# A change to a kernel

A Trainium2 kernel in Tile for eight cores. Each change is traced through the code before it is run; then its result is given, and at the end why.

## The inputs

From the reference program:

~~~python
D_MODEL = 1024
BATCH = 1
SEQ = 256
DEPTH = 2
N_MIXERS = 2
N_ATTN_LAYERS = (DEPTH + 1) // 2
N_HGRN_LAYERS = DEPTH // 2
DILATED_GROUPS = ((128, 1), (512, 4), (2048, 16))
N_GROUPS = len(DILATED_GROUPS)
ATTN_HEADS = 8
ATTN_HEAD_DIM = D_MODEL // ATTN_HEADS
ATTN_WIDTH = ATTN_HEADS * ATTN_HEAD_DIM
NUM_BUCKETS = 32
MAX_DISTANCE = 2048
HGRN_HEADS = 8
HGRN_KDIM = 128
HGRN_VDIM = D_MODEL // HGRN_HEADS
HGRN_FWD = HGRN_HEADS * HGRN_KDIM
HGRN_CHUNK = 64
FFN_HIDDEN = ((8 * D_MODEL // 3 + 255) // 256) * 256
RMS_EPS = 1e-6
kernel_name = "hybrid_dilated_attn_hgrn2_swiglu_adaln"
_drawn_inputs = setup_float32
def setup_float32(seed: int = 0) -> dict:
    key = jax.random.key(0)
    ks = jax.random.split(key, 20)
    f32 = jnp.float32
    def nrm(k, shape, fan_in, mult=1.0):
        return jax.random.normal(k, shape, f32) * (mult * fan_in ** -0.5)
    def gain(k, shape):
        return 1.0 + 0.05 * jax.random.normal(k, shape, f32)
    return {
        "x": jax.random.normal(ks[0], (BATCH, SEQ, D_MODEL), f32),
        "c": jax.random.normal(ks[1], (BATCH, D_MODEL), f32),
        "rel_bias": 0.5 * jax.random.normal(ks[2], (NUM_BUCKETS, N_GROUPS * ATTN_HEADS), f32),
        "ada_w": nrm(ks[3], (DEPTH, D_MODEL, 6 * D_MODEL), D_MODEL, 0.5),
        "ada_b": 0.02 * jax.random.normal(ks[4], (DEPTH, 6 * D_MODEL), f32),
        "norm_mix": gain(ks[5], (DEPTH, D_MODEL)),
        "norm_ffn": gain(ks[6], (DEPTH, D_MODEL)),
        "attn_w_qkv": nrm(ks[7], (N_ATTN_LAYERS, D_MODEL, N_GROUPS * 3 * ATTN_WIDTH), D_MODEL),
        "attn_w_out": nrm(ks[8], (N_ATTN_LAYERS, ATTN_WIDTH, D_MODEL), ATTN_WIDTH),
        "attn_q_gain": gain(ks[9], (N_ATTN_LAYERS, N_GROUPS, ATTN_HEAD_DIM)),
        "attn_k_gain": gain(ks[10], (N_ATTN_LAYERS, N_GROUPS, ATTN_HEAD_DIM)),
        "hgrn_w_in": nrm(ks[11], (N_HGRN_LAYERS, D_MODEL, 2 * HGRN_FWD + 2 * D_MODEL), D_MODEL),
        "hgrn_w_out": nrm(ks[12], (N_HGRN_LAYERS, D_MODEL, D_MODEL), D_MODEL),
        "hgrn_gnorm": gain(ks[13], (N_HGRN_LAYERS, HGRN_VDIM)),
        "hgrn_lower_bounds": jax.random.normal(ks[14], (DEPTH, HGRN_FWD), f32),
        "ffn_w1": nrm(ks[15], (DEPTH, D_MODEL, FFN_HIDDEN), D_MODEL),
        "ffn_w3": nrm(ks[16], (DEPTH, D_MODEL, FFN_HIDDEN), D_MODEL),
        "ffn_w2": nrm(ks[17], (DEPTH, FFN_HIDDEN, D_MODEL), FFN_HIDDEN),
    }
def setup_float32(seed=0):
    import zlib
    import numpy as np
    out = dict(_drawn_inputs(seed))
    spreads = {}
    factors = {'norm_mix': 4.039,
     'attn_q_gain': 8.0,
     'attn_k_gain': 8.0,
     'hgrn_gnorm': 5.375,
     'hgrn_lower_bounds': 3.429,
     'norm_ffn': 3.932}
    for name, (base, spread) in spreads.items():
        noise = np.random.default_rng([zlib.crc32(name.encode()), seed]).standard_normal(out[name].shape)
        drawn = base * np.exp(spread * noise) if base else spread * noise
        out[name] = __import__('jax').numpy.asarray(drawn.astype(out[name].dtype))
    for name, factor in factors.items():
        out[name] = (out[name] * factor).astype(out[name].dtype)
    return out
def setup_inputs():
    return {k: jnp.asarray(v).astype(jnp.bfloat16) for k, v in setup_float32(0).items()}
~~~

## The kernel

This version passes the check below. Parts that the changes do not touch are left out, as marked.

~~~python
import numpy as np
import concourse.bass as bass
from concourse import mybir
BF = mybir.dt.bfloat16
FH = mybir.dt.float16
F32 = mybir.dt.float32
ACT = mybir.ActivationFunctionType
ALU = mybir.AluOpType
AX = mybir.AxisListType
CORES = ("core_a", "core_b", "hbm")
EPS = 1e-6
def input_shard_spec():
    return {
        "norm_ffn": (None, CORES),
        "hgrn_lower_bounds": (None, CORES),
        "attn_w_out": (None, None, CORES),
        "hgrn_w_out": (None, None, CORES),
        "ffn_w1": (None, None, CORES),
        "ffn_w3": (None, None, CORES),
        "ffn_w2": (None, None, CORES),
    }
def t5_bucket(n):
    n = np.asarray(n, dtype=np.int64)
    large = 16 + (np.log(np.maximum(n, 1) / 16) / np.log(2048 / 16) * 16).astype(np.int64)
    return np.where(n < 16, n, np.minimum(large, 31)).astype(np.int32)
def bias_onehot():
    oh = np.zeros((33, 3, 384), np.float32)
    for g, (window, dil) in enumerate(((128, 1), (512, 4), (2048, 16))):
        steps = window // dil
        buckets = t5_bucket(np.arange(steps + 1) * dil)
        for y in range(384):
            d = 255 - y
            if d >= 0 and d % dil == 0 and d // dil <= steps:
                oh[buckets[d // dil], g, y] = 1.0
            else:
                oh[32, g, y] = 1.0
    return oh
def level_masks():
    m = np.zeros((128, 6, 32), np.float32)
    s = np.arange(128)[:, None] % 32
    t = np.arange(32)[None, :]
    m[:, 0, :] = s == t
    for l in range(1, 6):
        h = 1 << (l - 1)
        m[:, l, :] = (s // (2 * h) == t // (2 * h)) & (s % (2 * h) < h) & (t % (2 * h) >= h)
    return m
def kernel(tc, ins, outs):
# ... lines 48 to 50 left out
    PE, V, S, G, SP = nc.tensor, nc.vector, nc.scalar, nc.gpsimd, nc.sync
    out = outs[0]
    oh_c = nc.inline_tensor(bias_onehot().astype(bf), name="bias_onehot")
    mask_c = nc.inline_tensor(level_masks().astype(bf), name="level_masks")
    id_c = nc.inline_tensor(np.eye(128, dtype=np.float32).astype(bf), name="identity")
    from contextlib import ExitStack
    with ExitStack() as es:
# ... lines 58 to 60 left out
        dr = es.enter_context(tc.tile_pool(name="dr", bufs=1, space=bass.MemoryType.DRAM))
        tmp = es.enter_context(tc.sbuf_pool(name="tmp", bufs=2))
        def T(name, shape, dt=BF, tag=None):
            return sb.tile(shape, dt, name=name, **({"tag": tag} if tag else {}))
        def TT(name, shape, dt=BF):
            return tmp.tile(shape, dt, name=name, tag=name)
        def bank(shape, dt=F32):
            return ps.tile(shape, dt, name="bank", tag="bank")
        recv_m0a = T("recv_m0a", [128, 8, 2], F32)
        recv_m0b = T("recv_m0b", [128, 8, 4], F32)
        recv_m1a = T("recv_m1a", [128, 8, 2], F32)
# ... lines 72 to 87 left out
        def exchange(dst, src, mode="repeat", pattern="R p f -> S p R f", view=None):
            sem = sems[id(dst)]
            inc = cc.remote_dma_broadcast_einops(dst[:] if view is None else view, src, remote_sem=sem, **{mode: pattern})
            cc.wait_inc(sem, inc, acquire=[dst[:]])
# ... lines 92 to 106 left out
        S.dma_start(out=vc[:], in_=ins["c"][0].rearrange("(k p) -> k p", p=128))
        S.dma_start(out=ident[:], in_=id_c[:, :])
# ... lines 109 to 112 left out
        for k in range(0, 8, 4):
            SP.dma_start(out=w0a[:, k : k + 4], in_=asrc[0][:, k : k + 4, bass.ds(pid * 256, 256)])
        SP.dma_start(out=vb[:], in_=ins["ada_b"][0][bass.ds(pid * 256, 256)].rearrange("(k p) -> k p", p=128))
        wbank = psw.tile([128, 512], F32, name="wbank")
        def warm(n):
            for _ in range(n):
                PE.matmul(wbank[:], lhsT=wz[:, 0:128], rhs=wz[:], start=True, stop=True)
# ... lines 120 to 127 left out
        def load_wq(g, sections):
            step = 2 if g == 0 and sections == (0, 1) else 4
            for k in range(0, 8, step):
                for j in sections:
                    SP.dma_start(out=wq[:, g, k : k + step, j], in_=wsrc[g][:, k : k + step, j, bass.ds(pid * 128, 128)])
        load_wq(0, (0, 1))
        load_wq(1, (0, 1))
# ... lines 135 to 142 left out
        warm_act = T("warm_act", [1, 2], F32)
        S.activation(out=warm_act[:, 1:2], in_=mhalf[0:1, 0:1], func=ACT.Tanh)
        ident16 = T("ident16", [128, 128], FH)
        ident32 = T("ident32", [128, 128], F32)
        V.tensor_copy(ident16[:], ident[:])
        G.tensor_copy(ident32[:], ident[:])
        def transpose_rows(src, n):
            p = bank([128, n], BF)
            PE.transpose(p[:], src[0:n, :], ident[0:n, 0:n])
            return p
        def rsqrt_act(dst, src, n):
            t = TT(f"ms_ln{n}", [128, n], F32)
            S.activation(out=t[:], in_=src, func=ACT.Ln, bias=epsb[:])
            S.activation(out=dst, in_=t[:], func=ACT.Exp, scale=-0.5)
        def rsqrt_eps(dst, src, n=2):
            t = TT(f"ms_eps{n}", [128, n], F32)
            V.tensor_scalar(out=t[:], in0=src, scalar1=EPS, scalar2=None, op0=ALU.add)
            G.tensor_tensor(out=dst, in0=t[:], in1=mhalf[:, 0:n], op=ALU.pow)
        warm(3)
        p = transpose_rows(vc, 8)
        vct = T("vct", [128, 8], F32)
        V.tensor_scalar(out=vct[:], in0=p[:], scalar1=0.5, scalar2=None, op0=ALU.mult)
        tct = T("tct", [128, 8], F32)
        S.activation(out=tct[:], in_=vct[:], func=ACT.Tanh)
        cact = T("cact", [128, 8], FH)
        V.scalar_tensor_tensor(out=cact[:], in0=tct[:], scalar=1.0, in1=vct[:], op0=ALU.add, op1=ALU.mult)
        S.preload_act_table_set("natural_log_exp_and_others")
        def name_of(i):
            return i.ins.name if hasattr(i, "ins") else i.name
        def hold(load, until):
            dep = mybir.DependencyInfo(mybir.DependencyClass.Sync, mybir.DependencyReason.DATA)
            tc.add_manual_dep(load.ins, until, dep, reason="loads behind the exchange")
        def gemv(w, n):
            p = bank([128, n])
            for f in range(n):
                for k in range(8):
                    PE.matmul(p[:, f : f + 1], lhsT=w[:, k, f * 128 : (f + 1) * 128], rhs=cact[:, k : k + 1], start=k == 0, stop=k == 7)
            return p
        def send_mod(p, n, b, name, dst):
            m = T(name, [128, n], F32)
            i = V.tensor_tensor(out=m[:], in0=p[:], in1=b, op=ALU.add)
            exchange(dst, m[:])
            return i
        ssx = T("ssx", [128, 2], F32)
        junk = T("junk", [128, 1024])
        junk_v = T("junk_v", [128, 1024])
        S.activation(out=junk[:], in_=xt[:, 0], func=ACT.Square, scale=1.0 / 32, accum_out=ssx[:, 0:1])
        V.scalar_tensor_tensor(out=junk_v[:], in0=xt[:, 1], scalar=1.0 / 1024, in1=xt[:, 1], op0=ALU.mult, op1=ALU.mult, accum_out=ssx[:, 1:2])
        rsx = T("rsx", [128, 2], F32)
        rsqrt_act(rsx[:], ssx[:], 2)
        relo = T("relo", [33, 3])
        V.tensor_copy(relo[:], relb.rearrange("b (g h) -> b g h", g=3)[:, :, bass.ds(pid_v, 1)].squeeze(2))
        warm(8)
        p = transpose_rows(vb, 2)
        vbt = T("vbt", [128, 2], F32)
        V.tensor_copy(vbt[:], p[:])
        p = gemv(w0a, 2)
        send_mod(p, 2, vbt[:], "m0a", recv_m0a)
        rows = T("rows", [1, 3, 384])
        for g in range(3):
            prow = bank([1, 384])
            PE.matmul(prow[:], lhsT=relo[:, g : g + 1], rhs=oh[:, g], start=True, stop=True)
            S.copy(rows[:, g], prow[:])
        scratch = dr.tile([1, 3, 384], BF, name="scratch")
        SP.dma_start(out=scratch[:], in_=rows[:])
        load_wq(2, (0, 1))
        bias = T("bias", [128, 3, 256])
        sap = scratch[:]
        SP.dma_start(out=bias[:], in_=bass.AP(sap.tensor, sap.offset, [[1, 128], [384, 3], [1, 256]]))
        for g in range(3):
            load_wq(g, (2,))
# ... lines 214 to 223 left out
        V.tensor_copy(vet[:], p[:])
        warm(0)
        gains = T("gains", [128, 6], F32)
        V.tensor_scalar(out=gains[:, 0:3], in0=vet[:, 8:11], scalar1=128.0**-0.5, scalar2=None, op0=ALU.mult)
# ... lines 228 to 237 left out
        for r, src in vrows:
            SP.dma_start(out=vl[r : r + src.shape[0], :], in_=src)
        w0b = T("w0b", [128, 8, 512], tag="ada_b")
        for k in range(0, 8, 2):
            SP.dma_start(out=w0b[:, k : k + 2], in_=asrc[0][:, k : k + 2, bass.ds(pid * 512 + 2048, 512)])
        xo = T("xo", [128, 2, 128])
        V.tensor_copy(xo[:], xt[:, :, bass.ds(pid_v * 128, 128)])
        wo = [T("wo0", [128, 8, 128]), T("wo1", [128, 8, 128])]
        def load_wo(l, nm):
            first = None
            for k in range(0, 8, 2):
                i = SP.dma_start(out=wo[l][:, k : k + 2], in_=ins[nm][0].rearrange("(k p) n -> p k n", p=128)[:, k : k + 2])
                first = first or i
            return first
        load_wo(0, "attn_w_out")
        wf = [T(f"wf{l}", [128, 5632], tag="wq" if l else None) for l in range(2)]
        w1 = [t[:, 0:2816].rearrange("p (k n) -> p k n", k=8) for t in wf]
# ... lines 255 to 257 left out
        def up(w, k, j):
            if j == 2:
                return w[:, k, 256:352]
            return w[:, k, 0:256].rearrange("p (m two) -> p two m", two=2)[:, j]
        def load_up(l, step, which=(0, 1)):
            first = None
            for e in which:
                w, nm = ((w1, "ffn_w1"), (w3, "ffn_w3"))[e]
                for k in range(0, 8, step):
                    i = SP.dma_start(out=w[l][:, k : k + step], in_=ins[nm][l].rearrange("(k p) n -> p k n", p=128)[:, k : k + step])
                    first = first or i
            return first
        def load_down(l, part, half):
            r = slice(4 * half, 4 * half + 4)
            rows = ins["ffn_w2"][l].rearrange("(r q) n -> q r n", q=352)
            if part == 0:
                return SP.dma_start(out=wA[l][:, r], in_=rows[0:256, r].rearrange("(p j) r n -> p r j n", j=2))
            return SP.dma_start(out=wB[l][:, r], in_=rows[256:352, r])
        load_up(0, 1, (0,))
        w1a = T("w1a", [128, 8, 256], tag="ada_a")
        def load_w1a():
            for k in range(0, 8, 4):
                SP.dma_start(out=w1a[:, k : k + 4], in_=asrc[1][:, k : k + 4, bass.ds(pid * 256, 256)])
        wh = T("wh", [128, 8, 4, 128])
        hsrc = ins["hgrn_w_in"][0].rearrange("(k p) (s c) -> p k s c", p=128, s=4)
        masks = T("masks", [128, 6, 32])
        def load_wh(s, half, until=None):
            k = slice(4 * half, 4 * half + 4)
            i = SP.dma_start(out=wh[:, k, s], in_=hsrc[:, k, s, bass.ds(pid * 128, 128)])
            if until:
                hold(i, until)
        w1b = T("w1b", [128, 8, 512], tag="ada_b")
        def load_w1b():
            first = None
            for k in range(0, 8, 2):
                i = SP.dma_start(out=w1b[:, k : k + 2], in_=asrc[1][:, k : k + 2, bass.ds(pid * 512 + 2048, 512)])
                first = first or i
            return first
        mod0 = recv_m0a[:].rearrange("p r f -> p (r f)")
        a0 = T("a0", [128, 8], F32)
        V.scalar_tensor_tensor(out=a0[:], in0=mod0[:, 8:16], scalar=1.0, in1=vet[:, 0:8], op0=ALU.add, op1=ALU.mult)
        hT = T("hT", [128, 8, 256], FH, tag="th")
        for k in range(8):
            src = xnT[where[k][0]][:, where[k][1]]
            if k % 2:
                S.activation(out=hT[:, k], in_=src, func=ACT.Identity, scale=a0[:, k : k + 1], bias=mod0[:, k : k + 1])
            else:
                V.tensor_scalar(out=hT[:, k], in0=src, scalar1=a0[:, k : k + 1], scalar2=mod0[:, k : k + 1], op0=ALU.mult, op1=ALU.add)
# ... lines 306 to 315 left out
        def qk_mm(g, banks, ks=range(8)):
            for k in ks:
                for t in range(2):
                    PE.matmul(banks[t][:], lhsT=hT[:, k, t * 128 : (t + 1) * 128], rhs=wq[:, g, k, 0:2], start=k == 0, stop=k == 7)
        def v_mm(a, b, ts=(0, 1), ks=range(8)):
            for t in ts:
                for k in ks:
                    PE.matmul(vbank[t][:, a:b], lhsT=hT[:, k, t * 128 : (t + 1) * 128], rhs=wq[:, a:b, k, 2], start=k == 0, stop=k == 7)
        def qk_norm(g, banks):
# ... lines 325 to 327 left out
            for t in range(2):
                for j in range(2):
                    S.activation(out=junk[:, 0:128], in_=banks[t][:, j], func=ACT.Square, scale=128.0**-0.5, accum_out=st[:, t, j : j + 1])
            rsqrt_act(rq[:].rearrange("p t j -> p (t j)"), st[:].rearrange("p t j -> p (t j)"), 4)
            for j in range(2):
# ... lines 333 to 335 left out
                else:
                    S.mul(qn[:, 1, j], banks[1][:, j], rq[:, 1, j : j + 1])
            return qn
        flip = T("flip", [128, 128])
        V.tensor_copy(flip[:], bass.AP(ident[:].tensor, ident[:].offset + 127, [ident[:].ap[0], [-1, 128]]))
        def turn(g, qn):
# ... lines 342 to 349 left out
            else:
                S.mul(qTn[:], tp[0][:].rearrange("p t s -> p (t s)"), gains[:, g : g + 1])
            V.tensor_scalar(out=kTn[:], in0=tp[1][:].rearrange("p t s -> p (t s)"), scalar1=gains[:, 3 + g : 4 + g], scalar2=None, op0=ALU.mult)
            return qTn, kTn
        def bias_mm(g):
            s0 = sc0[:, g]
            s1 = sc1[0][:, g] if g < 2 else sc1[1][:]
            PE.matmul(s0, lhsT=flip[:], rhs=bias[:, g, 128:256], start=True, stop=False)
            PE.matmul(s1, lhsT=flip[:], rhs=bias[:, g], start=True, stop=False)
        def scores(g, qTn, kTn):
            s0 = sc0[:, g]
            s1 = sc1[0][:, g] if g < 2 else sc1[1][:]
            PE.matmul(s1, lhsT=qTn[:, 128:256], rhs=kTn[:], start=False, stop=True)
            PE.matmul(s0, lhsT=qTn[:, 0:128], rhs=kTn[:, 0:128], start=False, stop=True)
        nm = T("nm", [128, 4], F32)
        def pair():
            return [bank([128, 2, 128]), bank([128, 2, 128])]
# ... lines 367 to 383 left out
        V.tensor_reduce(out=nm[:, 2:3], in_=sc1[0][:].rearrange("p g s -> p (g s)"), axis=AX.X, op=ALU.max, negate=True)
# ... lines 385 to 397 left out
        pT1 = T("pT1", [128, 3, 2, 128], FH)
        oT = [[T(f"oT{l}{h}", [128, 128], FH) for h in range(2)] for l in range(2)]
        def inverse(t):
            V.reciprocal(rl[:, t : t + 1], ll[:, t : t + 1])
            V.tensor_scalar(out=dg[:, t], in0=ident[:], scalar1=rl[:, t : t + 1], scalar2=None, op0=ALU.mult)
        V.tensor_reduce(out=nm[:, 0:1], in_=sc0[:].rearrange("p g s -> p (g s)"), axis=AX.X, op=ALU.max, negate=True)
        S.activation(out=p0[:], in_=sc0[:], func=ACT.Exp, bias=nm[:, 0:1], accum_out=ll[:, 0:1])
        V.tensor_reduce(out=nm[:, 3:4], in_=sc1[1][:], axis=AX.X, op=ALU.max, negate=True)
        V.tensor_tensor(out=nm[:, 1:2], in0=nm[:, 2:3], in1=nm[:, 3:4], op=ALU.min)
        S.activation(out=p1[:, 0:2], in_=sc1[0][:], func=ACT.Exp, bias=nm[:, 1:2], accum_out=ll[:, 2:3])
        S.activation(out=p1[:, 2], in_=sc1[1][:], func=ACT.Exp, bias=nm[:, 1:2], accum_out=ll[:, 3:4])
        inverse(0)
        V.tensor_copy(vg[:, 0], vbank[0][:])
        S.copy(vg[:, 1], vbank[1][:])
        p = transpose_rows(vl, 16)
        vlt = T("vlt", [128, 16], F32)
        b = bank([128, 3, 128])
        for g in range(3):
            PE.matmul(b[:, g], lhsT=p0[:, g], rhs=dg[:, 0], start=True, stop=True)
        warm(2)
        V.tensor_copy(pT0[:], b[:])
        V.tensor_copy(vlt[:], p[:])
        V.tensor_tensor(out=ll[:, 1:2], in0=ll[:, 2:3], in1=ll[:, 3:4], op=ALU.add)
        op = bank([128, 128])
        for g in range(3):
            PE.matmul(op[:], lhsT=vg[:, 0, g], rhs=pT0[:, g], start=g == 0, stop=g == 2)
        V.tensor_copy(oT[0][0][:], op[:])
        exchange(recv_o[0][0], oT[0][0][:])
        inverse(1)
        gm = bank([128, 4])
        def gemv_part(p, w, fs):
            for f in fs:
                for k in range(8):
                    PE.matmul(p[:, f : f + 1], lhsT=w[:, k, f * 128 : (f + 1) * 128], rhs=cact[:, k : k + 1], start=k == 0, stop=k == 7)
        gemv_part(gm, w0b, (0, 1, 2, 3))
        send_mod(gm, 4, vlt[:, 6:10], "m0b", recv_m0b)
        for h in range(2):
            b = bank([128, 3, 128])
# ... lines 436 to 439 left out
            else:
                S.copy(pT1[:, :, h], b[:])
        p = bank([128, 256], BF)
        for t in range(2):
            PE.transpose(p[:, t * 128 : (t + 1) * 128], xo[:, t], ident[:])
        warm(2)
        xr = T("xr0", [128, 256], F32)
        V.tensor_copy(xr[:], p[:])
        op = bank([128, 128])
        for h in range(2):
            for g in range(3):
                PE.matmul(op[:], lhsT=vg[:, h, g], rhs=pT1[:, g, h], start=g + h == 0, stop=g + h == 3)
        i = V.tensor_copy(oT[0][1][:], op[:])
        exchange(recv_o[0][1], oT[0][1][:])
        hold(load_up(0, 1, (1,)), name_of(i))
        mo0 = T("mo0", [128, 4], F32)
        mo1 = T("mo1", [128, 6], F32)
        def pick(dst, src):
            V.tensor_copy(dst, src[:].rearrange("p r f -> p (r f)").rearrange("p (s r) -> p s r", r=8)[:, :, bass.ds(pid_v, 1)].squeeze(2))
        pick(mo0[:], recv_m0b)
        stages = [
            (mo0[:, 0:1], mo0[:, 2:3], mo0[:, 1:2], vlt[:, 0:1]),
            (mo0[:, 3:4], mo1[:, 1:2], mo1[:, 0:1], vlt[:, 2:3]),
            (mo1[:, 2:3], mo1[:, 4:5], mo1[:, 3:4], vlt[:, 1:2]),
        ]
        HALF = (slice(0, 128), slice(128, 256))
        paid = {}
        def prepare_x(i, xr):
            gate, sc, sh, gain = stages[i]
            a = T(f"a_{i}", [128, 2], F32)
            V.scalar_tensor_tensor(out=a[:, 0:1], in0=sc, scalar=1.0, in1=gain, op0=ALU.add, op1=ALU.mult)
            V.tensor_tensor(out=a[:, 1:2], in0=a[:, 0:1], in1=gate, op=ALU.mult)
            ax = T(f"ax{i}", [128, 256], F32, tag="ax")
            V.tensor_scalar(out=ax[:], in0=xr[:], scalar1=a[:, 0:1], scalar2=None, op0=ALU.mult)
            pay = [T(f"pay{i}{h}", [128, 128 if h else 130]) for h in range(2)]
            V.tensor_copy(pay[0][:, 128:130], sh.to_broadcast([128, 2]))
            xnew = T(f"xnew{i}", [128, 256], F32)
            return gate, a, ax, pay, xr, xnew
        def share_x(i, h, yp, prep):
            gate, a, ax, pay, xr, xnew = prep
            paid[i, h] = V.scalar_tensor_tensor(out=pay[h][:, 0:128], in0=yp, scalar=a[:, 1:2], in1=ax[:, HALF[h]], op0=ALU.mult, op1=ALU.add)
            exchange(recv_x[i][h], pay[h][:])
            V.scalar_tensor_tensor(out=xnew[:, HALF[h]], in0=yp, scalar=gate, in1=xr[:, HALF[h]], op0=ALU.mult, op1=ALU.add)
            sq = TT("sqx", [128, 128])
            S.activation(out=sq[:], in_=xnew[:, HALF[h]], func=ACT.Square)
            return sq
        def share_s(i, h, sq):
            sp = bank([128, 1])
            PE.matmul(sp[:], lhsT=sq[:], rhs=ones_c[:], start=True, stop=True)
            sr = T(f"sr{i}{h}", [128, 1], F32)
            totalled[i, h] = name_of(V.tensor_scalar(out=sr[:], in0=sp[:], scalar1=EPS / 8, scalar2=None, op0=ALU.add))
            exchange(recv_s[i][h], sr[:])
        arrived, totalled = {}, {}
        def rstd_diag(i, h):
            m = TT("rs_m", [128, 1], F32)
            ins_ = V.tensor_reduce(out=m[:], in_=recv_s[i][h][:].rearrange("p r t -> p t r"), axis=AX.X, op=ALU.add)
            arrived[i, h] = name_of(ins_)
            r = TT("rs_r", [128, 1], F32)
            G.tensor_tensor(out=r[:], in0=m[:], in1=mhalf[:, 0:1], op=ALU.pow)
            return r
        def rstd_spread(r):
            d = TT("rs_d", [128, 128], F32)
            S.mul(d[:], ident32[:], r[:])
            return d
        def rstd_row(d, p, rstd, h):
            PE.matmul(p[:, h], lhsT=ones32[:], rhs=d[:], start=True, stop=True)
            S.copy(rstd[:, h], p[:, h])
        def project(i, h, p, w):
            n = 128 if h else 129
            for k in range(8):
                PE.matmul(p[:, 0:n], lhsT=w[k], rhs=recv_x[i][h][:, k, 0:n], start=k == 0, stop=k == 7)
        def out_proj(l, h):
            p = bank([128, 128])
            for k in range(8):
                PE.matmul(p[:], lhsT=wo[l][:, k], rhs=recv_o[l][h][:, k], start=k == 0, stop=k == 7)
            return p
        def ffn(l, i, sq_b, early, mid, late, after):
# ... lines 517 to 521 left out
            def proj(h, j, which=(0, 1)):
                n = sizes[j]
                if (h, j) not in hs:
                    hs[h, j] = bank([128, 2, 128 if h else 130])
                for e in which:
                    w = (w1, w3)[e][l]
                    project(i, h, hs[h, j][:n, e], [up(w, k, j) for k in range(8)])
            def flush():
                if todo:
                    h, j, args = todo.pop()
                    i = V.scalar_tensor_tensor(out=u[h][j][:], **args)
                    exchange(recv_u[2 * l + h][j], u[h][j][:])
                    after(h, j, name_of(i))
            def gate_up(h, j):
                n = sizes[j]
                b = hs[h, j]
                t = TT("t13", [128, 2, 128], F32)
                s1 = TT("s1", [128, 128], F32)
                if h == 0:
                    V.tensor_copy(cc_[:n, j], b[:n, :, 128])
                V.tensor_tensor(out=t[:n], in0=b[:n, :, 0:128], in1=rstd[:n, h].unsqueeze(1).to_broadcast([n, 2, 128]), op=ALU.mult)
                S.activation(out=s1[:n], in_=t[:n, 0], func=ACT.Silu, bias=cc_[:n, j, 0:1])
                flush()
                todo.append((h, j, dict(in0=t[:n, 1], scalar=cc_[:n, j, 1:2], in1=s1[:n], op0=ALU.add, op1=ALU.mult)))
            rp = bank([128, 2, 128])
            if l == 0:
                proj(0, 0, (0,))
                share_s(i, 1, sq_b)
                d = rstd_spread(rstd_diag(i, 0))
                proj(0, 1, (0,))
                proj(0, 2, (0,))
                proj(0, 0, (1,))
                rstd_row(d, rp, rstd, 0)
                proj(0, 1, (1,))
            else:
                proj(0, 0, (0,))
                share_s(i, 1, sq_b)
                d = rstd_spread(rstd_diag(i, 0))
                proj(0, 0, (1,))
                proj(0, 1)
                rstd_row(d, rp, rstd, 0)
            r = rstd_diag(i, 1)
            gate_up(0, 0)
            d = rstd_spread(r)
            proj(0, 2, (1,) if l == 0 else (0, 1))
            gate_up(0, 1)
            proj(1, 0, (0,))
            rstd_row(d, rp, rstd, 1)
            proj(1, 0, (1,))
            gate_up(0, 2)
            early()
            proj(1, 1)
            gate_up(1, 0)
            proj(1, 2)
            gate_up(1, 1)
            mid()
            gate_up(1, 2)
            flush()
            late()
        def columns(l, y, t, j):
            n = sizes[j]
            for r in range(8):
                w, u = (wA[l][:, r, j] if j < 2 else wB[l][:, r]), recv_u[2 * l + t][j][:, r]
                PE.matmul(y[:], lhsT=u if l else w, rhs=w if l else u, start=j == r == 0, stop=j == 2 and r == 7)
        prep = prepare_x(0, xr)
        sq_a = share_x(0, 0, out_proj(0, 0)[:], prep)
        warm(3)
        y = out_proj(0, 1)
        share_s(0, 0, sq_a)
        sq = share_x(0, 1, y[:], prep)
        lb = T("lb", [128, 8], F32)
        V.tensor_tensor(out=lb[:, 0:1], in0=vlt[:, 4:5], in1=vlt[:, 5:6], op=ALU.max)
        V.tensor_scalar(out=lb[:, 1:3], in0=vlt[:, 4:6], scalar1=lb[:, 0:1], scalar2=None, op0=ALU.subtract)
        S.activation(out=lb[:, 3:5], in_=lb[:, 1:3], func=ACT.Exp)
        S.activation(out=warm_act[:, 1:2], in_=mhalf[0:1, 0:1], func=ACT.Silu)
        xr = prep[-1]
        G.memset(amf[:], 0.0)
        hold(load_down(0, 0, 0), name_of(paid[0, 1]))
        load_down(0, 0, 1)
        load_w1a()
        load_down(0, 1, 0)
        load_down(0, 1, 1)
        ya = [bank([128, 128])]
        def mid0():
            columns(0, ya[0], 0, 0)
        hb = T("hb", [128, 4], F32)
        def early0():
            V.tensor_tensor(out=lb[:, 5:6], in0=lb[:, 3:4], in1=lb[:, 4:5], op=ALU.add)
            V.reciprocal(lb[:, 6:7], lb[:, 5:6])
            V.tensor_tensor(out=hb[:, 0:1], in0=lb[:, 4:5], in1=lb[:, 6:7], op=ALU.mult)
            V.tensor_scalar(out=hb[:, 1:2], in0=hb[:, 0:1], scalar1=-0.5, scalar2=0.5, op0=ALU.mult, op1=ALU.add)
            V.tensor_tensor(out=hb[:, 2:3], in0=hb[:, 0:1], in1=hb[:, 1:2], op=ALU.add)
            V.tensor_scalar(out=hb[:, 3:4], in0=hb[:, 1:2], scalar1=-1.0, scalar2=None, op0=ALU.mult)
            p = bank([128, 2])
            gemv_part(p, w1a, (0, 1))
            send_mod(p, 2, vlt[:, 10:12], "m1a", recv_m1a)
        preps = []
        def late0():
            pick(mo1[:, 0:2], recv_m1a)
            preps.append(prepare_x(1, xr))
        def after0(h, j, op):
            for s, half in {(0, 1): ((1, 0), (1, 1)), (1, 0): ((0, 0),), (1, 1): ((0, 1),), (1, 2): ((2, 0),)}.get((h, j), ()):
                load_wh(s, half, op)
        ffn(0, 0, sq, early0, mid0, late0, after0)
        prep = preps[0]
        columns(0, ya[0], 0, 1)
        columns(0, ya[0], 0, 2)
        sq = share_x(1, 0, ya[0][:], prep)
        load_wh(2, 1, name_of(paid[1, 0]))
        ya.append(bank([128, 128]))
        columns(0, ya[1], 1, 0)
        columns(0, ya[1], 1, 1)
        share_s(1, 0, sq)
        warm(2)
        columns(0, ya[1], 1, 2)
        sq_b = share_x(1, 1, ya[1][:], prep)
        load_wh(3, 0, name_of(paid[1, 1]))
        xr = prep[-1]
        suf = T("suf", [128, 256], F32)
        th = T("th", [128, 4, 256], F32, tag="th")
        hc = T("hc", [128, 4], F32)
        kk = T("kk", [128, 256], F32)
        qq = T("qq", [128, 256], F32)
        pre = T("pre", [128, 256], F32)
        pb = [T(f"pb{l}", [128, 256 >> l], F32) for l in range(8)]
        tf = T("tf", [128, 256], F32)
        fb = T("fb", [128, 128], F32)
        hrstd = T("hrstd", [128, 2, 128], F32)
        rp = bank([128, 2, 128])
        fq = [bank([128, 2, 130]) for _ in range(2)]
        vg2 = [bank([128, 2, 130]) for _ in range(2)]
        def ph(s, h):
            return fq[h][:, s] if s < 2 else vg2[s - 2][:, h]
        def two(t):
            return t.rearrange("p (h s) -> p h s", h=2)
        def hproj(s, h):
            project(1, h, ph(s, h), [wh[:, k, s] for k in range(8)])
        def forget(h):
            c = HALF[h]
            if h:
                V.tensor_tensor(out=th[:, 1, c], in0=fb[:], in1=rp[:, 1], op=ALU.mult)
            else:
                V.tensor_tensor(out=th[:, 1, c], in0=ph(1, h)[:, 0:128], in1=hrstd[:, h], op=ALU.mult)
            S.activation(out=tf[:, c], in_=th[:, 1, c], func=ACT.Tanh, bias=hc[:, 1:2], scale=0.5)
            V.tensor_tensor(out=th[:, 0, c], in0=ph(0, h)[:, 0:128], in1=hrstd[:, h], op=ALU.mult)
            V.tensor_scalar(out=pb[0][:, c], in0=tf[:, c], scalar1=hb[:, 1:2], scalar2=hb[:, 2:3], op0=ALU.mult, op1=ALU.add)
            V.tensor_scalar(out=kk[:, c], in0=tf[:, c], scalar1=hb[:, 3:4], scalar2=hb[:, 1:2], op0=ALU.mult, op1=ALU.add)
        def query(h):
            c = HALF[h]
            S.activation(out=qq[:, c], in_=th[:, 0, c], func=ACT.Silu, bias=hc[:, 0:1])
        hproj(1, 0)
        d = rstd_spread(rstd_diag(1, 0))
        share_s(1, 1, sq_b)
        hproj(0, 0)
        rstd_row(d, rp, hrstd, 0)
        V.tensor_scalar(out=hc[:, 1:2], in0=ph(1, 0)[:, 128:129], scalar1=0.5, scalar2=None, op0=ALU.mult)
        V.tensor_copy(hc[:, 0:1], ph(0, 0)[:, 128:129])
        d = rstd_spread(rstd_diag(1, 1))
        forget(0)
        hproj(0, 1)
        hproj(1, 1)
        S.copy(fb[:], ph(1, 1)[:, 0:128])
        rstd_row(d, rp, hrstd, 1)
        query(0)
        hproj(2, 0)
        G.memset(suf[:], 1.0)
        load_wh(3, 1, totalled[1, 1])
        SP.dma_start(out=masks[:], in_=mask_c[:, :, :])
        load_w1b()
        load_wo(1, "hgrn_w_out")
        load_up(1, 2)
        load_down(1, 0, 0)
        load_down(1, 0, 1)
        forget(1)
        query(1)
        def values(s):
            V.tensor_copy(hc[:, s : s + 1], ph(s, 0)[:, 128:129])
            V.tensor_tensor(out=two(th[:, s]), in0=vg2[s - 2][:, :, 0:128], in1=hrstd[:], op=ALU.mult)
        S.copy(zq[0][:], qq[:])
        S.copy(zk[0][:], kk[:])
        hproj(2, 1)
        hproj(3, 0)
        hproj(3, 1)
        vT = T("vT", [128, 256])
        vh = T("vh", [128, 2, 128])
        sg = T("sg", [128, 256], F32)
        sgn = T("sgn", [128, 256], F32)
        def half(t, m, second):
            a = t[:]
            return bass.AP(a.tensor, a.offset + (m if second else 0), [a.ap[0], [2 * m, 128 // m], [1, m]])
        def spread(t, first, step, m):
            a = t[:]
            return bass.AP(a.tensor, a.offset + first, [a.ap[0], [step, 128 // m], [0, m]])
        cb = bank([128, 6, 2, 32])
        c6 = bank([128, 2, 128])
        def small(l):
            k = zk[l if l > 1 else 0]
            for t in range(2):
                for j in range(4):
                    c = slice(t * 128 + 32 * j, t * 128 + 32 * j + 32)
                    PE.matmul(cb[32 * j : 32 * j + 32, l, t], lhsT=k[:, c], rhs=zq[l][:, c], start=True, stop=True, skip_group_check=True)
        small(0)
        for l in range(1, 9):
# ... lines 725 to 728 left out
            if l < 8:
                cur = pre if l > 1 else pb[0]
                V.tensor_tensor(out=half(zq[l], m, True), in0=half(qq, m, True), in1=half(cur, m, True), op=ALU.mult)
                if l > 1:
                    (V if l > 5 else G).tensor_tensor(out=half(zk[l], m, False), in0=half(kk, m, False), in1=half(suf, m, False), op=ALU.mult)
                if l < 7:
                    V.tensor_tensor(out=half(pre, m, True), in0=half(cur, m, True), in1=spread(cur, m - 1, 2 * m, m), op=ALU.mult)
                if l == 1:
                    G.tensor_copy(half(pre, m, False), half(pb[0], m, False))
                nxt = spread(pb[l - 1], 1, 2, m)
                if l == 1:
                    G.tensor_copy(half(suf, m, False), nxt)
                elif l < 7:
                    G.tensor_tensor(out=half(suf, m, False), in0=half(suf, m, False), in1=nxt, op=ALU.mult)
                else:
                    G.tensor_tensor(out=suf[:, 0:64], in0=suf[:, 0:64], in1=pb[6][:, 1:2].to_broadcast([128, 64]), op=ALU.mult)
            if l == 1:
                values(2)
                S.activation(out=vT[:], in_=th[:, 2], func=ACT.Identity, bias=hc[:, 2:3])
            if l == 3:
                p = bank([128, 2, 128], BF)
                for t in range(2):
                    PE.transpose(p[:, t], vT[:, t * 128 : (t + 1) * 128], ident[:])
                S.copy(vh[:], p[:])
            if l < 6:
                small(l)
            if l == 5:
                values(3)
                S.activation(out=sg[:], in_=th[:, 3], func=ACT.Silu, bias=hc[:, 3:4])
                S.mul(sgn[:], sg[:], vlt[:, 3:4])
                m1b = gemv(w1b, 4)
            if l == 6:
                warm(1)
            if l == 6:
                for t in range(2):
                    for j in (0, 2):
                        c = t * 128 + 32 * j
                        PE.matmul(c6[32 * j : 32 * j + 32, t, 0:32], lhsT=zk[6][:, c : c + 32], rhs=zq[6][:, c + 32 : c + 64], start=True, stop=True, skip_group_check=True)
                for j in (0, 2):
                    S.copy(amf[32 * j : 32 * j + 32, :, 32 * (j + 1) : 32 * (j + 2)], c6[32 * j : 32 * j + 32, :, 0:32])
                cm = T("cm", [128, 2, 32, 6], F32)
                V.tensor_tensor(out=cm[:].rearrange("p t s l -> p l t s"), in0=cb[:], in1=masks[:].unsqueeze(2).to_broadcast([128, 6, 2, 32]), op=ALU.mult)
            if l == 7:
                c7 = bank([128, 2, 64])
                for t in range(2):
                    PE.matmul(c7[0:64, t], lhsT=zk[7][:, t * 128 : t * 128 + 64], rhs=zq[7][:, t * 128 + 64 : t * 128 + 128], start=True, stop=True)
                S.copy(amf[0:64, :, 64:128], c7[0:64])
                cs = T("cs", [128, 2, 32], F32)
                V.tensor_reduce(out=cs[:], in_=cm[:], axis=AX.X, op=ALU.add)
                V.tensor_tensor(out=half(pre, m, True), in0=half(pre, m, True), in1=spread(pre, m - 1, 2 * m, m), op=ALU.mult)
                for j in range(4):
                    (G.tensor_copy if j % 2 else S.copy)(amf[32 * j : 32 * j + 32, :, 32 * j : 32 * j + 32], cs[32 * j : 32 * j + 32])
                send_mod(m1b, 4, vlt[:, 12:16], "m1b", recv_m1b)
            if l == 8:
                V.tensor_tensor(out=zk[l][:, 0:128], in0=kk[:, 0:128], in1=suf[:, 0:128], op=ALU.mult)
                V.tensor_tensor(out=zq[l][:, 128:256], in0=qq[:, 128:256], in1=pre[:, 128:256], op=ALU.mult)
        warm(1)
        op = [bank([128, 128]), bank([128, 128])]
        b = bank([128, 128])
        aoff = T("aoff", [128, 128])
        ost = T("ost", [128, 2], F32)
        orr = T("orr", [128, 2], F32)
        on = T("on", [128, 2, 128], FH)
        def square(t):
            S.activation(out=junk[:, 0:128], in_=op[t][:], func=ACT.Square, scale=128.0**-0.5, accum_out=ost[:, t : t + 1])
            rsqrt_eps(orr[:, t : t + 1], ost[:, t : t + 1], 1)
        def give(t):
            V.tensor_scalar(out=on[:, t], in0=op[t][:], scalar1=orr[:, t : t + 1], scalar2=None, op0=ALU.mult)
            p = bank([128, 128], FH)
            PE.transpose(p[:], on[:, t], ident16[:])
            V.tensor_tensor(out=oT[1][t][:], in0=p[:], in1=sgn[:, HALF[t]], op=ALU.mult)
            exchange(recv_o[1][t], oT[1][t][:])
        PE.matmul(op[0][:], lhsT=amf[:, 0], rhs=vh[:, 0], start=True, stop=True)
        PE.matmul(b[:], lhsT=zk[8][:, 0:128], rhs=zq[8][:, 128:256], start=True, stop=True)
        warm(1)
        V.tensor_copy(aoff[:], b[:])
        square(0)
        PE.matmul(op[1][:], lhsT=amf[:, 1], rhs=vh[:, 1], start=True, stop=False)
        PE.matmul(op[1][:], lhsT=aoff[:], rhs=vh[:, 0], start=False, stop=True)
        square(1)
        warm(2)
        give(0)
        warm(2)
        give(1)
        warm(3)
        pick(mo1[:, 2:6], recv_m1b)
        prep = prepare_x(2, xr)
        dgate = T("dgate", [128, 128], F32)
        V.tensor_scalar(out=dgate[:], in0=ident32[:], scalar1=mo1[:, 5:6], scalar2=None, op0=ALU.mult)
        sq_a = share_x(2, 0, out_proj(1, 0)[:], prep)
        y = out_proj(1, 1)
        warm(2)
        share_s(2, 0, sq_a)
        warm(2)
        sq = share_x(2, 1, y[:], prep)
        xr = prep[-1]
        x_hi = T("x_hi", [128, 256])
        x_lo = T("x_lo", [128, 256])
        V.tensor_copy(x_hi[:], xr[:])
        V.tensor_tensor(out=x_lo[:], in0=xr[:], in1=x_hi[:], op=ALU.subtract)
        gate_row = T("gate_row", [128, 128], F32)
        x_rows = T("x_rows", [128, 2, 128], F32)
        yb = []
        def mid1():
            hold(load_down(1, 1, 0), totalled[2, 1])
            load_down(1, 1, 1)
            p = bank([128, 2, 128])
            for t in range(2):
                PE.matmul(p[:, t], lhsT=x_hi[:, HALF[t]], rhs=ident[:], start=True, stop=False)
                PE.matmul(p[:, t], lhsT=x_lo[:, HALF[t]], rhs=ident[:], start=False, stop=True)
            g = bank([128, 128])
            PE.matmul(g[:], lhsT=ones32[:], rhs=dgate[:], start=True, stop=True)
            yb.append(bank([128, 128]))
            columns(1, yb[0], 0, 0)
            return p, g
        def late1():
            S.copy(x_rows[:], pg[0][0][:])
            S.copy(gate_row[:], pg[0][1][:])
        pg = []
        ffn(1, 2, sq, lambda: None, lambda: pg.append(mid1()), late1, lambda h, j, op: None)
        yb.append(bank([128, 128]))
        fin = [T(f"fin{t}", [128, 128]) for t in range(2)]
        scaled = [T(f"scaled{t}", [128, 128], F32) for t in range(2)]
        def finish(t):
            V.tensor_tensor(out=scaled[t][:], in0=yb[t][:], in1=gate_row[:], op=ALU.mult)
            V.tensor_tensor(out=fin[t][:], in0=scaled[t][:], in1=x_rows[:, t], op=ALU.add)
            exchange(recv_f[t], fin[t][:], pattern="R p f -> S p (R f)")
            SP.dma_start(out=out[0][t * 128 : (t + 1) * 128], in_=recv_f[t][:])
        columns(1, yb[0], 0, 1)
        columns(1, yb[0], 0, 2)
# ... lines 859 to 863 left out
~~~

## The check

Each version is built for the chip and then run in the instruction-level simulator with its race detector on. The run must end, and the outputs must be finite and agree with the reference within bounds. A version can fail by a data race, a semaphore race, a deadlock, NaN or inf, wrong values, a read of memory that it has not written, or a refusal by the build. The simulator fills memory that was never written with NaN and refuses most reads of bytes that still belong to an earlier tile. Tile gives a tile its slot at its first write; tiles of one tag take their slots in the order in which the code first writes them, while other ready work may be reordered; a deadlock over slots is found when the kernel is built.

## Change 1, to the kernel above

~~~diff
--- before.py
+++ after.py
@@ -469,6 +469,9 @@
             a = T(f"a_{i}", [128, 2], F32)
             V.scalar_tensor_tensor(out=a[:, 0:1], in0=sc, scalar=1.0, in1=gain, op0=ALU.add, op1=ALU.mult)
             V.tensor_tensor(out=a[:, 1:2], in0=a[:, 0:1], in1=gate, op=ALU.mult)
+            return i, a, xr
+        def prepare_pay(i, a, xr):
+            gate, sc, sh, gain = stages[i]
             ax = T(f"ax{i}", [128, 256], F32, tag="ax")
             V.tensor_scalar(out=ax[:], in0=xr[:], scalar1=a[:, 0:1], scalar2=None, op0=ALU.mult)
             pay = [T(f"pay{i}{h}", [128, 128 if h else 130]) for h in range(2)]
@@ -576,14 +579,14 @@
             gate_up(1, 1)
             mid()
             gate_up(1, 2)
+            late()
             flush()
-            late()
         def columns(l, y, t, j):
             n = sizes[j]
             for r in range(8):
                 w, u = (wA[l][:, r, j] if j < 2 else wB[l][:, r]), recv_u[2 * l + t][j][:, r]
                 PE.matmul(y[:], lhsT=u if l else w, rhs=w if l else u, start=j == r == 0, stop=j == 2 and r == 7)
-        prep = prepare_x(0, xr)
+        prep = prepare_pay(*prepare_x(0, xr))
         sq_a = share_x(0, 0, out_proj(0, 0)[:], prep)
         warm(3)
         y = out_proj(0, 1)
@@ -604,6 +607,9 @@
         ya = [bank([128, 128])]
         def mid0():
             columns(0, ya[0], 0, 0)
+            pick(mo1[:, 0:2], recv_m1a)
+            preps.append(prepare_x(1, xr))
+        preps = []
         hb = T("hb", [128, 4], F32)
         def early0():
             V.tensor_tensor(out=lb[:, 5:6], in0=lb[:, 3:4], in1=lb[:, 4:5], op=ALU.add)
@@ -614,20 +620,15 @@
             V.tensor_scalar(out=hb[:, 3:4], in0=hb[:, 1:2], scalar1=-1.0, scalar2=None, op0=ALU.mult)
             p = bank([128, 2])
             gemv_part(p, w1a, (0, 1))
-            send_mod(p, 2, vlt[:, 10:12], "m1a", recv_m1a)
-        preps = []
+            load_wh(1, 0, name_of(send_mod(p, 2, vlt[:, 10:12], "m1a", recv_m1a)))
         def late0():
-            pick(mo1[:, 0:2], recv_m1a)
-            preps.append(prepare_x(1, xr))
-        def after0(h, j, op):
-            for s, half in {(0, 1): ((1, 0), (1, 1)), (1, 0): ((0, 0),), (1, 1): ((0, 1),), (1, 2): ((2, 0),)}.get((h, j), ()):
-                load_wh(s, half, op)
-        ffn(0, 0, sq, early0, mid0, late0, after0)
+            preps[0] = prepare_pay(*preps[0])
+        ffn(0, 0, sq, early0, mid0, late0, lambda h, j, op: None)
         prep = preps[0]
         columns(0, ya[0], 0, 1)
         columns(0, ya[0], 0, 2)
         sq = share_x(1, 0, ya[0][:], prep)
-        load_wh(2, 1, name_of(paid[1, 0]))
+        load_wh(1, 1, name_of(paid[1, 0]))
         ya.append(bank([128, 128]))
         columns(0, ya[1], 1, 0)
         columns(0, ya[1], 1, 1)
@@ -635,7 +636,7 @@
         warm(2)
         columns(0, ya[1], 1, 2)
         sq_b = share_x(1, 1, ya[1][:], prep)
-        load_wh(3, 0, name_of(paid[1, 1]))
+        load_wh(0, 0, name_of(paid[1, 1]))
         xr = prep[-1]
         suf = T("suf", [128, 256], F32)
         th = T("th", [128, 4, 256], F32, tag="th")
@@ -663,45 +664,50 @@
             else:
                 V.tensor_tensor(out=th[:, 1, c], in0=ph(1, h)[:, 0:128], in1=hrstd[:, h], op=ALU.mult)
             S.activation(out=tf[:, c], in_=th[:, 1, c], func=ACT.Tanh, bias=hc[:, 1:2], scale=0.5)
-            V.tensor_tensor(out=th[:, 0, c], in0=ph(0, h)[:, 0:128], in1=hrstd[:, h], op=ALU.mult)
             V.tensor_scalar(out=pb[0][:, c], in0=tf[:, c], scalar1=hb[:, 1:2], scalar2=hb[:, 2:3], op0=ALU.mult, op1=ALU.add)
+        def keys(h):
+            c = HALF[h]
             V.tensor_scalar(out=kk[:, c], in0=tf[:, c], scalar1=hb[:, 3:4], scalar2=hb[:, 1:2], op0=ALU.mult, op1=ALU.add)
         def query(h):
             c = HALF[h]
+            V.tensor_tensor(out=th[:, 0, c], in0=ph(0, h)[:, 0:128], in1=hrstd[:, h], op=ALU.mult)
             S.activation(out=qq[:, c], in_=th[:, 0, c], func=ACT.Silu, bias=hc[:, 0:1])
         hproj(1, 0)
         d = rstd_spread(rstd_diag(1, 0))
         share_s(1, 1, sq_b)
-        hproj(0, 0)
+        load_wh(0, 1, totalled[1, 1])
+        load_wh(2, 0)
+        load_wh(2, 1)
+        load_w1b()
+        load_wh(3, 0)
+        load_wh(3, 1)
+        SP.dma_start(out=masks[:], in_=mask_c[:, :, :])
+        load_wo(1, "hgrn_w_out")
+        load_up(1, 2)
         rstd_row(d, rp, hrstd, 0)
         V.tensor_scalar(out=hc[:, 1:2], in0=ph(1, 0)[:, 128:129], scalar1=0.5, scalar2=None, op0=ALU.mult)
+        hproj(1, 1)
+        forget(0)
+        S.copy(fb[:], ph(1, 1)[:, 0:128])
+        d = rstd_spread(rstd_diag(1, 1))
+        keys(0)
+        warm(2)
+        rstd_row(d, rp, hrstd, 1)
+        hproj(0, 0)
+        hproj(0, 1)
+        forget(1)
         V.tensor_copy(hc[:, 0:1], ph(0, 0)[:, 128:129])
-        d = rstd_spread(rstd_diag(1, 1))
-        forget(0)
-        hproj(0, 1)
-        hproj(1, 1)
-        S.copy(fb[:], ph(1, 1)[:, 0:128])
-        rstd_row(d, rp, hrstd, 1)
         query(0)
+        query(1)
+        keys(1)
         hproj(2, 0)
+        hproj(2, 1)
         G.memset(suf[:], 1.0)
-        load_wh(3, 1, totalled[1, 1])
-        SP.dma_start(out=masks[:], in_=mask_c[:, :, :])
-        load_w1b()
-        load_wo(1, "hgrn_w_out")
-        load_up(1, 2)
-        load_down(1, 0, 0)
-        load_down(1, 0, 1)
-        forget(1)
-        query(1)
         def values(s):
             V.tensor_copy(hc[:, s : s + 1], ph(s, 0)[:, 128:129])
             V.tensor_tensor(out=two(th[:, s]), in0=vg2[s - 2][:, :, 0:128], in1=hrstd[:], op=ALU.mult)
         S.copy(zq[0][:], qq[:])
         S.copy(zk[0][:], kk[:])
-        hproj(2, 1)
-        hproj(3, 0)
-        hproj(3, 1)
         vT = T("vT", [128, 256])
         vh = T("vh", [128, 2, 128])
         sg = T("sg", [128, 256], F32)
@@ -742,23 +748,21 @@
                     G.tensor_tensor(out=half(suf, m, False), in0=half(suf, m, False), in1=nxt, op=ALU.mult)
                 else:
                     G.tensor_tensor(out=suf[:, 0:64], in0=suf[:, 0:64], in1=pb[6][:, 1:2].to_broadcast([128, 64]), op=ALU.mult)
-            if l == 1:
+            if l == 2:
                 values(2)
                 S.activation(out=vT[:], in_=th[:, 2], func=ACT.Identity, bias=hc[:, 2:3])
-            if l == 3:
+            if l == 4:
                 p = bank([128, 2, 128], BF)
                 for t in range(2):
                     PE.transpose(p[:, t], vT[:, t * 128 : (t + 1) * 128], ident[:])
                 S.copy(vh[:], p[:])
             if l < 6:
                 small(l)
+            if l == 4:
+                m1b = gemv(w1b, 4)
             if l == 5:
-                values(3)
-                S.activation(out=sg[:], in_=th[:, 3], func=ACT.Silu, bias=hc[:, 3:4])
-                S.mul(sgn[:], sg[:], vlt[:, 3:4])
-                m1b = gemv(w1b, 4)
-            if l == 6:
-                warm(1)
+                hproj(3, 0)
+                hproj(3, 1)
             if l == 6:
                 for t in range(2):
                     for j in (0, 2):
@@ -792,27 +796,32 @@
         def square(t):
             S.activation(out=junk[:, 0:128], in_=op[t][:], func=ACT.Square, scale=128.0**-0.5, accum_out=ost[:, t : t + 1])
             rsqrt_eps(orr[:, t : t + 1], ost[:, t : t + 1], 1)
+        gave = []
         def give(t):
             V.tensor_scalar(out=on[:, t], in0=op[t][:], scalar1=orr[:, t : t + 1], scalar2=None, op0=ALU.mult)
             p = bank([128, 128], FH)
             PE.transpose(p[:], on[:, t], ident16[:])
-            V.tensor_tensor(out=oT[1][t][:], in0=p[:], in1=sgn[:, HALF[t]], op=ALU.mult)
+            gave.append(name_of(V.tensor_tensor(out=oT[1][t][:], in0=p[:], in1=sgn[:, HALF[t]], op=ALU.mult)))
             exchange(recv_o[1][t], oT[1][t][:])
         PE.matmul(op[0][:], lhsT=amf[:, 0], rhs=vh[:, 0], start=True, stop=True)
         PE.matmul(b[:], lhsT=zk[8][:, 0:128], rhs=zq[8][:, 128:256], start=True, stop=True)
         warm(1)
+        values(3)
         V.tensor_copy(aoff[:], b[:])
         square(0)
+        S.activation(out=sg[:], in_=th[:, 3], func=ACT.Silu, bias=hc[:, 3:4])
         PE.matmul(op[1][:], lhsT=amf[:, 1], rhs=vh[:, 1], start=True, stop=False)
         PE.matmul(op[1][:], lhsT=aoff[:], rhs=vh[:, 0], start=False, stop=True)
         square(1)
+        S.mul(sgn[:], sg[:], vlt[:, 3:4])
         warm(2)
         give(0)
         warm(2)
         give(1)
+        hold(load_down(1, 0, 0), gave[1])
         warm(3)
         pick(mo1[:, 2:6], recv_m1b)
-        prep = prepare_x(2, xr)
+        prep = prepare_pay(*prepare_x(2, xr))
         dgate = T("dgate", [128, 128], F32)
         V.tensor_scalar(out=dgate[:], in0=ident32[:], scalar1=mo1[:, 5:6], scalar2=None, op0=ALU.mult)
         sq_a = share_x(2, 0, out_proj(1, 0)[:], prep)
@@ -830,7 +839,8 @@
         x_rows = T("x_rows", [128, 2, 128], F32)
         yb = []
         def mid1():
-            hold(load_down(1, 1, 0), totalled[2, 1])
+            hold(load_down(1, 0, 1), totalled[2, 1])
+            load_down(1, 1, 0)
             load_down(1, 1, 1)
             p = bank([128, 2, 128])
             for t in range(2):
~~~

### Trace

1. The diff in order.
   - `prepare_x` is split. It now returns `i, a, xr`, and a new `prepare_pay` makes `ax`, `pay`, `xnew`.
   - `ffn`: `late()` moves ahead of the last `flush()`.
   - `mid0` gains `pick(mo1[:, 0:2], recv_m1a)` and `preps.append(prepare_x(1, xr))`. `late0` turns `preps[0]` into the full tuple, and `after0` goes.
   - The eight `load_wh` calls get new places; the first four get new holds and the last four have none. `load_w1b`, `masks`, `load_wo` and `load_up` move up.
   - `forget` loses its `th[:, 0]` write to `query` and its `kk` write to `keys`. The `hproj` calls are reordered.
   - In the level loop, `values(2)` moves to l=2, the `vT` transpose to l=4, `gemv(w1b)` to l=4, and `hproj(3,*)` to l=5 (bank `vg2[1]`). `warm(1)` at l=6 goes.
   - `values(3)`, `sg` and `sgn` move behind the loop.
   - `load_down(1,0,0)` is held on `gave[1]`. `load_down(1,0,1)` moves into `mid1`, held on `totalled[2,1]`.

2. Names and tuples. `prepare_pay(*prepare_x(0, xr))` passes three values and returns `gate, a, ax, pay, xr, xnew`, the six that `share_x` unpacks. `prep[-1]` is still `xnew`. Stages 0 and 2 use the nested form. For stage 1, `preps` is assigned below the `def mid0` but before `ffn(0, ...)` calls it. At that call `xr` is `xnew0`, because `xr = prep[-1]` has run and the next rebinding follows `ffn`. `late0` replaces the 3-tuple before `prep = preps[0]`. `send_mod` returns its Vector instruction `i`, so `name_of` gets an object it knows.

3. Is `mo1[:, 0:2]` written before its reads? `stages[1]` reads `mo1[:,1:2]` in `prepare_x` and `mo1[:,0:1]` in `prepare_pay`. The pick comes first, in `mid0`. Its source `recv_m1a` is exchanged in `early0`, which `ffn` calls before `mid()`. The exchange's `acquire=[dst[:]]` ties the pick to the arrival. `xnew0` was filled by both `share_x(0, h)` calls.

4. Can the earlier pick hang the eight cores? Vector now waits for every core's m1a before `gate_up(1,2)` and the last `flush`. Each core sends m1a in `early0`, needing only `w1a`, `cact` and `vlt`. The u exchanges that precede it need nothing from after the pick. So no send of m1a sits behind a wait for m1a. The exchange order is unchanged as well: neither `late0` nor `late1` exchanges anything, so moving it across `flush` swaps no pair. The pending `todo` arguments are the `t` and `s1` of `gate_up(1,2)`, and `late` asks for no tmp tile of those tags. Part of `ffn` is left out; the printed calls settle this.

5. Are all weights loaded before use? New `load_wh` calls: (1,0) until the m1a add, (1,1) until `paid[1,0]`, (0,0) until `paid[1,1]`, (0,1) until `totalled[1,1]`, then (2,0), (2,1), (3,0), (3,1). That is all eight, each written earlier in the code than the `hproj` of its section. `hproj(1,0)` needs only section 1, and (0,1) stands behind it. `w1b` is loaded before `gemv` at l=4, and `masks` before l=6.

6. Can the holds close a cycle on the SP queue? The first waits for the m1a add, which needs `w1a`, issued earlier on SP. `paid[1,0]` needs `columns(0, ya[0], ...)`, whose `wA[0]`, `wB[0]` loads are ahead on SP. `paid[1,1]` is alike. `totalled[1,1]` needs the `share_s` matmul, which TensorE reaches after `hproj(1,0)`; that needs section 1 only, both halves ahead of this hold. `gave[1]` needs `sgn`, hence `hproj(3,*)`, hence (3,0) and (3,1), also ahead. `totalled[2,1]` needs `share_s(2,1)`, which `ffn(1)` runs near its start, with `proj(0, 0, (0,))` before it reading `w1[1]`, loaded by `load_up(1, 2)` earlier. Every edge points backwards.

7. `wA[1]` arrives later. Its first reader is `columns(1, yb[0], 0, 0)` in `mid1`, reading rows r = 0..7 at j=0. Rows 0..3 come after `give(1)`, rows 4..7 at the head of `mid1`, in front of that call. `wB[1]` is loaded there too, ahead of j=2. The declarations of `wA` and `wB` are left out, so their tags are not judged; no load of another printed weight tile falls between the old and the new first write.

8. The forget chain. `rstd_row(d, rp, hrstd, 0)` writes `hrstd[:,0]`; then `hc[:,1:2]` is taken from `ph(1,0)[:,128:129]`, which `project` fills since n=129 at h=0. `forget(0)` has both. `fb` is copied from `ph(1,1)` after `hproj(1,1)`. The second `d` is used by the second `rstd_row`, so `rp[:,1]` is written before `forget(1)` reads it, one PSUM input beside SBUF `fb`. `hc[:,0:1]` follows `hproj(0,0)` and precedes `query(0)`. `keys(0)` and `keys(1)` fill both halves of `kk`, `query` both halves of `qq`, before `S.copy(zq[0][:], qq[:])` and the `zk[0]` copy. Nothing is read unwritten.

9. Does `hproj(0,0)` damage section 1 in `fq[0]`? The Trainium skill's PSUM page says a first matmul clears written bits over the whole bank in its quadrants, not data. Section 1 was closed with `stop=k == 7`, so no open group loses its bits, and its columns differ. Reads of `fq[0]` by Vector and writes by TensorE in one bank are ordered by Tile's bank-level dependencies.

10. PSUM slots of tag `bank`. First writes now run `fq[0]`, `sp`, `rp`, `fq[1]`, `vg2[0]`, `cb`, `p` (l=4), `m1b`, `vg2[1]`, `c6`, `c7`, `op[0]`, `b`, `op[1]`. The pool's count is left out. At the loop's entry the old code had `vg2[0]`, `vg2[1]` and `cb` live; now `vg2[1]` is absent. `vg2[0]` ends at l=2. At l=6 the live set is `cb`, `m1b`, `vg2[1]`, `c6`: four. Behind the loop it is `vg2[1]`, `op[0]`, `b`, and `values(3)` frees the first before `op[1]`. The old head held `rp`, two `fq` and two `vg2` together, five, so the demand does not grow past it. Could a tile wait for a slot freed only by itself? The longest new span, `vg2[1]`, sees `c6`, `c7`, `op[0]`, `b` begin within it, making five live even if none were freed.

11. Late values. `values(3)` reads `vg2[1]` after `hproj(3,0)` and `hproj(3,1)`, both at l=5, and `hrstd` is complete. It writes `hc[:,3:4]` and `th[:,3]`; `sg` reads both; `sgn` follows `square(1)` and precedes `give(0)`. At l=4 `vT` is two levels old and `vh` is filled before `op[0]` uses it. The moved `hproj(3,*)` reads `recv_x[1]` later; the allocation lines are left out, but the printed receive tiles have their own names and no tag, and stage 2 sends into `recv_x[2]`.

12. Weighing. No new operand breaks an engine rule: the moved Vector and Scalar instructions keep their forms and GpSimd gains no PSUM operand. The riskiest access is `values(3)` reading `vg2[1]` behind the loop, closed by `hproj(3, 0)` and `hproj(3, 1)` under `if l == 5`. Next is the pick in `mid0`, closed by the m1a exchange in `early0`. What remains is unseen tags and the unseen bank count. The forecast is a pass.

Verdict before the run: it passes the check (chance of passing: 87 in 100).

### Result

The version passed the check.

## Why change 1 passed

A near version read memory that it had not written, or went out of bounds:

~~~text
concourse.bass_interp.WorkerFailure: Worker process crashed during simulation: 1 (exit code 1), 3 (exit code 1), 4 (exit code 1), 5 (exit code 1), 7 (exit code 1), 8 (exit code 1)
Worker 1 raised RuntimeError: Attempt to read data for sbuf tensor wh_350 (id: 86) accessed memory that's uninitialized
(The other workers' errors are in this exception's `raised`, and on stderr.)
~~~

From that version to this one:

~~~diff
--- before.py
+++ after.py
@@ -676,4 +676,13 @@
         d = rstd_spread(rstd_diag(1, 0))
         share_s(1, 1, sq_b)
+        load_wh(0, 1, totalled[1, 1])
+        load_wh(2, 0)
+        load_wh(2, 1)
+        load_w1b()
+        load_wh(3, 0)
+        load_wh(3, 1)
+        SP.dma_start(out=masks[:], in_=mask_c[:, :, :])
+        load_wo(1, "hgrn_w_out")
+        load_up(1, 2)
         rstd_row(d, rp, hrstd, 0)
         V.tensor_scalar(out=hc[:, 1:2], in0=ph(1, 0)[:, 128:129], scalar1=0.5, scalar2=None, op0=ALU.mult)
@@ -695,13 +704,4 @@
         hproj(2, 1)
         G.memset(suf[:], 1.0)
-        load_wh(0, 1, totalled[1, 1])
-        load_wh(2, 0)
-        load_wh(2, 1)
-        load_w1b()
-        load_wh(3, 0)
-        load_wh(3, 1)
-        SP.dma_start(out=masks[:], in_=mask_c[:, :, :])
-        load_wo(1, "hgrn_w_out")
-        load_up(1, 2)
         def values(s):
             V.tensor_copy(hc[:, s : s + 1], ph(s, 0)[:, 128:129])
~~~

The place most easily broken is the half-load of section 0 of `wh`. `hproj(0, 0)` calls `project` over k = 0..7 on `wh[:, k, 0]`. `load_wh(0, 0, name_of(paid[1, 1]))` fills k = 0..3, and only `load_wh(0, 1, totalled[1, 1])` fills k = 4..7. In the passing version that call stands right after `share_s(1, 1, sq_b)`, ahead of `hproj(0, 0)`. Tile therefore sees a write before a read and makes the matmuls wait for the DMA.

In the near version the same block stood after `hproj(2, 1)`, behind `G.memset(suf[:], 1.0)`. The reads of section 0, half 1, and of both halves of section 2 then came first in the code, and a load written later cannot feed them. Its run stopped with a read of `wh_350` that was "uninitialized". The message names the tile, not the instruction; likely it was `hproj(0, 0)` at k = 4. The two versions differ only in where this block stands.

The deciding rule comes from the code and the message: dependencies follow code order, and the simulator refuses most reads of bytes that were never written, as it did here for `wh`. The hold on `totalled[1, 1]` only delays the load.

On a chip. No chip run of this version is shown, and a pass in the simulator leaves that open.

The trace in hindsight. Step 5 decided it: every `load_wh` "written earlier in the code than the `hproj` of its section"; it places (0,1) behind `hproj(1,0)`, which needs section 1 only, and leaves its first reader, `hproj(0,0)`, unnamed.

Step 10 is false twice. "The old head held `rp`, two `fq` and two `vg2` together, five": in code order `vg2[1]` is first written by `hproj(3, 0)`, after `forget(1)`, the last reader of `rp` and `fq`. "Five live even if none were freed": with `cb` and `m1b`, both begun earlier, the count is seven.

Steps 4, 7, 10 and 11 lean on left-out lines: parts of `ffn`, the tags of `wA` and `wB`, the bank count, the receive tiles. The pass settles these doubts for the check. Step 12 named `values(3)` riskiest, a safe place, but not the one the near version lost.

To carry over. When a change moves or reorders weight loads issued in halves, match each half with the first matmul that reads it in code order; a hold on a load delays it but does not place it before a reader.
